# A change to a kernel

A Trainium2 kernel in Tile. Each change is traced through the code before it is run; then its result is given, and at the end why.

## The inputs

From the reference program:

~~~python
D_MODEL = 1024
BATCH = 1
SEQ = 512
DEPTH = 1
GRID_W = 64
CTX_LEN = 256
N_ADA = 6
DIFF_HEADS = 8
DIFF_DH = 64
Q_W = 2 * DIFF_HEADS * DIFF_DH
K_W = 2 * DIFF_HEADS * DIFF_DH
V_W = DIFF_HEADS * 2 * DIFF_DH
ATTN_OUT = V_W
Q_BLK = 128
ROPE_BASE = 10000.0
SGU_CHUNK = 128
SGU_GROUPS = 8
SGU_W = 1024
SGU_GROUP_W = SGU_W // SGU_GROUPS
Z_W = 2 * SGU_W
GATE_W = 2 * D_MODEL
IN_W = Q_W + K_W + V_W + Z_W + GATE_W
PEER_HEADS = 8
PEER_N_KEYS = 128
PEER_N_EXPERTS = PEER_N_KEYS * PEER_N_KEYS
PEER_TOPK = 16
PEER_PK_DIM = 128
PEER_Q_DIM = 2 * PEER_PK_DIM
PEER_BLK = 128
RMS_EPS = 1e-6
kernel_name = 'hybrid_diffattn_sgu_peer_dit_layer'
_drawn_inputs = setup_inputs
def setup_inputs(seed: int = 0) -> dict:
    key = jax.random.key(seed)
    ks = jax.random.split(key, 28)
    D = D_MODEL
    def nrm(k, shape, scale):
        return jax.random.normal(k, shape, jnp.float32) * scale
    return {
        'x': nrm(ks[0], (BATCH, SEQ, D), 1.0),
        'c': nrm(ks[1], (BATCH, D), 1.0),
        'ctx': nrm(ks[2], (BATCH, CTX_LEN, D), 1.0),
        'c_ctx': nrm(ks[3], (D,), 1.0),
        'w_ada': nrm(ks[4], (DEPTH, D, N_ADA * D), 0.2 * D ** -0.5),
        'b_ada': nrm(ks[5], (DEPTH, N_ADA * D), 0.02),
        'g_pre_mix': 1.0 + nrm(ks[6], (DEPTH, D), 0.02),
        'g_post_mix': 1.0 + nrm(ks[7], (DEPTH, D), 0.02),
        'g_pre_ffn': 1.0 + nrm(ks[8], (DEPTH, D), 0.02),
        'g_post_ffn': 1.0 + nrm(ks[9], (DEPTH, D), 0.02),
        'w_in': nrm(ks[10], (DEPTH, D, IN_W), D ** -0.5),
        'b_gate': nrm(ks[11], (DEPTH, GATE_W), 0.02),
        'lambda_q1': nrm(ks[12], (DEPTH, DIFF_DH), 0.1),
        'lambda_k1': nrm(ks[13], (DEPTH, DIFF_DH), 0.1),
        'lambda_q2': nrm(ks[14], (DEPTH, DIFF_DH), 0.1),
        'lambda_k2': nrm(ks[15], (DEPTH, DIFF_DH), 0.1),
        'subln_g': 1.0 + nrm(ks[16], (DEPTH, 2 * DIFF_DH), 0.02),
        'sgu_ln_g': 1.0 + nrm(ks[17], (DEPTH, SGU_W), 0.02),
        'sgu_ln_b': nrm(ks[18], (DEPTH, SGU_W), 0.02),
        'sgu_w': nrm(ks[19], (DEPTH, SGU_GROUPS, SGU_CHUNK, SGU_CHUNK), SGU_CHUNK ** -0.5),
        'sgu_b': 1.0 + nrm(ks[20], (DEPTH, SGU_GROUPS, SGU_CHUNK), 0.02),
        'w_branch_attn': nrm(ks[21], (DEPTH, ATTN_OUT, D), ATTN_OUT ** -0.5),
        'w_branch_sgu': nrm(ks[22], (DEPTH, SGU_W, D), SGU_W ** -0.5),
        'w_out': nrm(ks[23], (DEPTH, D, D), D ** -0.5),
        'peer_w_query': nrm(ks[24], (DEPTH, D, PEER_HEADS * PEER_Q_DIM), D ** -0.5),
        'peer_sub_keys': nrm(ks[25], (DEPTH, 2, PEER_N_KEYS, PEER_PK_DIM), PEER_PK_DIM ** -0.5),
        'peer_u': nrm(ks[26], (DEPTH, PEER_N_EXPERTS, D), D ** -0.5),
        'peer_v': nrm(ks[27], (DEPTH, PEER_N_EXPERTS, D), D ** -0.5),
    }
def setup_inputs(seed=0):
    import zlib
    import numpy as np
    out = dict(_drawn_inputs(seed))
    spreads = {}
    factors = {'g_pre_mix': 6.108,
     'g_post_mix': 7.556,
     'g_pre_ffn': 2.878,
     'g_post_ffn': 8.0,
     'b_gate': 8.0,
     'lambda_q1': 4.827,
     'lambda_k1': 2.951,
     'lambda_q2': 8.0,
     'lambda_k2': 4.675,
     'subln_g': 8.0,
     'sgu_ln_g': 8.0,
     'sgu_ln_b': 8.0,
     'sgu_b': 8.0}
    for name, (base, spread) in spreads.items():
        noise = np.random.default_rng([zlib.crc32(name.encode()), seed]).standard_normal(out[name].shape)
        drawn = base * np.exp(spread * noise) if base else spread * noise
        out[name] = __import__('jax').numpy.asarray(drawn.astype(out[name].dtype))
    for name, factor in factors.items():
        out[name] = (out[name] * factor).astype(out[name].dtype)
    return out
~~~

## The kernel

This version passes the check below. Parts that the changes do not touch are left out, as marked.

~~~python
import math
from collections import deque
from contextlib import ExitStack
import numpy as np
import concourse.bacc as bacc
import concourse.bass as bass
import concourse.tile as tile
from concourse import mybir
from concourse.bass_utils import run_bass_kernel_spmd
from concourse.masks import make_identity
F32 = mybir.dt.float32
F32R = mybir.dt.float32r
BF16 = mybir.dt.bfloat16
I32 = mybir.dt.int32
U32 = mybir.dt.uint32
AF = mybir.ActivationFunctionType
ALU = mybir.AluOpType
AX = mybir.AxisListType
PSUM = bass.MemoryType.PSUM
DRAM = bass.MemoryType.DRAM
P = 128
D = 1024
T = 512
NX = 256
NC_ = 8
NT = 4
GRID_W = 64
TOPK = 16
NH = 8
EPS = 1e-6
LAM_INIT = 0.8 - 0.6 * math.exp(0.0)
NEG = -3.0e38
C_GPM, C_GPOM, C_GPF, C_GPOF, C_ADA, C_GATE, C_SUB = 0, 8, 16, 24, 32, 80, 96
N_COLS = 97
R_C, R_CC, R_LNG, R_LNB, R_SB, R_LAM = 0, 1024, 2048, 3072, 4096, 5120
N_ROWS = 5376
IDX_V, IDX_K, IDX_Q, IDX_ZU, IDX_ZV = 0, 8, 16, 24, 32
IDX_GS, IDX_BS, IDX_GA, IDX_BA, IDX_OUT, IDX_QRY = 40, 48, 56, 64, 72, 80
N_W = 96
NA = 1
NB = NT - NA
TB = NB * P
AHEAD = 3
GCH = 8
NBLK = 128
SPILL = 74
def body(ctx, nc, tc, a, out):
    cp = ctx.enter_context(tc.tile_pool(name="cp", bufs=1))
    sm = ctx.enter_context(tc.tile_pool(name="sm", bufs=4))
    dp = ctx.enter_context(tc.tile_pool(name="dp", bufs=1, space=DRAM))
    wp = ctx.enter_context(tc.tile_pool(name="wp", bufs=3))
    fs = ctx.enter_context(ExitStack())
    fp = fs.enter_context(tc.tile_pool(name="fp", bufs=1))
    hs = ExitStack()
    hp_ = hs.enter_context(tc.tile_pool(name="hp", bufs=1))
    ident = cp.tile([P, P], F32, name="ident")
    make_identity(nc, ident)
    ones = cp.tile([P, P], F32, name="ones")
    nc.vector.memset(ones, 1.0)
    mhalf = cp.tile([P, 1], F32, name="mhalf")
    nc.vector.memset(mhalf, -0.5)
    cols = cp.tile([P, N_COLS], F32, name="cols")
    nc.sync.dma_start(cols, a["cols"])
    xnew_d = dp.tile([NT, P, D], F32, name="xnew_d")
    gS_d = dp.tile([SPILL, P, TB], F32, name="gS_d")
    G_d = dp.tile([NBLK // GCH, P, TB, GCH], F32, name="G_d")
    def rsqrt(o, x, scale, eps):
        n = o.shape[-1]
        nc.vector.tensor_scalar(o, x, scale, eps, op0=ALU.mult, op1=ALU.add)
        nc.gpsimd.tensor_tensor(o, o, mhalf.to_broadcast([P, n]), op=ALU.pow)
    def bcast_row(dst, off, n):
        nc.sync.dma_start(dst, a["rows"][:, off:off + n].to_broadcast([P, n]))
    U_START, U_QRY = (2, 0), ((1, 3), (1, 3))
    n_ahead = SPILL + AHEAD
    LAST = (4, 5, 6, 7, 0, 1, 2, 3)
    def plan():
        for kind in ("w", "w2"):
            for i in range(8):
                yield kind, IDX_V + i
        for j in range(NH):
            yield "w", IDX_Q + j
            yield "w", IDX_K + j
            if j:
                yield "w", IDX_ZU + j - 1
        yield "w", IDX_ZU + 7
        for n in range(5):
            yield "w", IDX_GS + n
        for i in range(8):
            yield "w", IDX_ZV + i
        for n in range(5, 8):
            yield "w", IDX_GS + n
        for n in range(4):
            yield "w", IDX_GA + n
        for n in range(8):
            yield "a", 16 + 2 * n
            yield "w", IDX_BS + n
            yield "a", 17 + 2 * n
        for n in range(4, 8):
            yield "w", IDX_GA + n
        for i, n in enumerate(LAST):
            yield "a", 32 + 2 * i
            yield "w", IDX_BA + n
            yield "a", 33 + 2 * i
        for i in range(8):
            yield "w", IDX_OUT + i
        us = iter(range(n_ahead))
        for k, kind in enumerate(("q", "w")):
            for _ in range(U_START[k]):
                yield "u", next(us)
            for i in range(16):
                yield kind, IDX_QRY + i
                if i % 4 in U_QRY[k]:
                    yield "u", next(us)
        for b in us:
            yield "u", b
        for b in range(NBLK):
            if b >= SPILL and b + AHEAD < NBLK:
                yield "u", b + AHEAD
            yield "v", b
    order = list(plan())
    place = {k: i for i, k in enumerate(order)}
    assert len(place) == len(order)
    on_pool = ({("u", b) for b in range(3, NBLK)} | {("v", b) for b in range(SPILL)} | {("w", IDX_V + i) for i in (1, 2, 3, 5, 6, 7)}
               | {("w", IDX_K + i) for i in range(16)} | {("w", IDX_QRY + i) for i in range(16)} | {("q", IDX_QRY + i) for i in range(0, 16, 2)})
    dest, ready, raws = {}, {}, {}
    RAWS, SPLITS = 4, 3
    state = {"load": 0, "split": 0}
    def w_load(i):
        kind, n = order[i]
        src = {"w": lambda: a["w"][n], "w2": lambda: a["w"][n], "q": lambda: a["w"][n], "a": lambda: a["wada"][n], "u": lambda: a["uT"][n],
               "v": lambda: a["uv"][n * P:(n + 1) * P, D:]}[kind]()
        r = wp.tile([P, D], F32, name="w_raw", tag="w_raw", bufs=RAWS)
        nc.sync.dma_start(r, src)
        raws[i] = r
    def w_split(i):
        r = raws.pop(i)
        if order[i][0] == "a":
            ready[i] = r
            return
        if order[i] in dest:
            hi, lo = dest[order[i]]
        else:
            hi = wp.tile([P, D], F32R, name="w_hi", tag="w_hi", bufs=3)
            lo = wp.tile([P, D], F32R, name="w_lo", tag="w_lo", bufs=3)
        nc.scalar.activation(hi, r, AF.Copy)
        eng = nc.gpsimd if order[i] in on_pool else nc.vector
        eng.tensor_tensor(lo, r, hi.bitcast(F32), op=ALU.subtract)
        ready[i] = (hi, lo)
    def w_ahead(loads, splits):
        while state["load"] < min(loads, len(order)):
            w_load(state["load"])
            state["load"] += 1
        while state["split"] < min(splits, len(order)):
            w_split(state["split"])
            state["split"] += 1
    def w_get(kind, n, splits=SPLITS):
        i = place[kind, n]
        w_ahead(i + RAWS, i + splits)
        return ready.pop(i)
    def mm3(ps, lh, ll, rh, rl, first, last):
        nc.tensor.matmul(ps, lh, rh, start=first, stop=False)
        nc.tensor.matmul(ps, lh, rl, start=False, stop=False)
        nc.tensor.matmul(ps, ll, rh, start=False, stop=last)
    hT = [hp_.tile([P, NC_, T], F32R, name=f"hT{k}") for k in range(2)]
    vnat = fp.tile([P, 6, D], F32, name="vnat", tag="big_a")
    zu_d = dp.tile([8, P, T], F32, name="zu_d")
    gs_d = dp.tile([5, P, T], F32, name="gs_d")
    ga_d = dp.tile([4, P, T], F32, name="ga_d")
    rc_d = dp.tile([1, NX], F32, name="rc_d")
    rows_d = dp.tile([4, D], F32, name="rows_d")
    mod = cp.tile([P, 2, 48], F32, name="mod")
    sil = [fp.tile([P, D], F32, name="sil0")]
    att = ExitStack()
    ap_ = att.enter_context(tc.tile_pool(name="attn1", bufs=1))
    hcT = [ap_.tile([P, NC_, NX], F32R, name=f"hcT{k}") for k in range(2)]
    ET = mybir.EngineType
    by_hand = {ET.Pool, ET.DVE, ET.Activation, ET.PE}
    with tc.manual_schedule(engines=by_hand), tc.tile_pool(name="st0", bufs=1) as s0, tc.tile_pool(name="st0w", bufs=4) as s0w:
        xT = s0.tile([P, NC_, T], F32, name="xT")
        cT = s0.tile([P, NC_, NX], F32, name="cT")
        for c in range(0, NC_, 2):
            nc.sync.dma_start(xT[:, c:c + 2], a["xT"][:, c:c + 2])
        sil.append(s0.tile([P, D], F32, name="sil1"))
        bcast_row(sil[0], R_C, D)
        sca = s0.tile([P, 2, 8], F32, name="sca")
        rb = [s0.tile([P, n], F32, name=f"rb{n}") for n in (T, NX)]
        ws, cn = {}, []
        def ada_load(c):
            for i in (8 + c, c):
                ws[i] = s0w.tile([P, D], F32, name="ada_w", bufs=8)
                nc.sync.dma_start(ws[i], a["wada"][i])
        ada_load(0)
        w_ahead(1, 0)
        ada_load(1)
        with tc.tile_pool(name="ps0", bufs=1, space=PSUM) as ps0:
            ssq = s0.tile([P, T], F32, name="ssq")
            for c in range(NC_):
                if c == 0:
                    nc.scalar.activation(ssq, xT[:, 0], AF.Square)
                    continue
                sq = s0w.tile([P, T], F32, name="sq", bufs=2)
                nc.scalar.activation(sq, xT[:, c], AF.Square)
                nc.vector.tensor_tensor(ssq, ssq, sq, op=ALU.add)
            pss = ps0.tile([P, NT], F32, name="pss")
            for i in range(NT):
                nc.tensor.matmul(pss[:, i:i + 1], ssq[:, i * P:i * P + P], ones[:, 0:1], start=True, stop=True)
            nc.scalar.activation(sil[0], sil[0], AF.Silu)
            rx = s0.tile([P, NT], F32, name="rx")
            nc.vector.tensor_scalar(rx, pss, 1.0 / D, EPS, op0=ALU.mult, op1=ALU.add)
            nc.gpsimd.tensor_tensor(rx, rx, mhalf.to_broadcast([P, NT]), op=ALU.pow)
            pr = ps0.tile([P, T], F32, name="prb")
            for i in range(NT):
                nc.tensor.matmul(pr[:, i * P:i * P + P], rx[:, i:i + 1].to_broadcast([P, P]), ident, start=True, stop=True)
            nc.scalar.activation(rb[0], pr, AF.Copy)
        def ctx_norm():
            rc = s0.tile([P, 2], F32, name="rc")
            for i in range(2):
                nc.scalar.activation(cn[i], cn[i], AF.Square, accum_out=rc[:, i:i + 1])
            rsqrt(rc, rc, 1.0 / D, EPS)
            nc.sync.dma_start(rc_d.rearrange("o (i p) -> p (o i)", p=P), rc)
            nc.sync.dma_start(rb[1], rc_d.to_broadcast([P, NX]))
            nc.scalar.activation(sil[1], sil[1], AF.Silu)
        def dots(c, k):
            for i in (8 + c, c):
                junk = s0w.tile([P, D], BF16, name="ada_j", bufs=1)
                nc.vector.scalar_tensor_tensor(junk, ws[i], 1.0, sil[k], op0=ALU.mult, op1=ALU.mult,
                                               accum_out=mod[:, k, i:i + 1])
            both = mod[:, k, c:16:8]
            nc.vector.tensor_tensor(both, both, cols[:, C_ADA + c:C_ADA + 16:8], op=ALU.add)
            nc.vector.scalar_tensor_tensor(sca[:, k, c:c + 1], mod[:, k, 8 + c:9 + c], 1.0, cols[:, C_GPM + c:C_GPM + c + 1],
                                           op0=ALU.add, op1=ALU.mult)
        def norm(c, k):
            nc.gpsimd.tensor_tensor((xT, cT)[k][:, c], (xT, cT)[k][:, c], rb[k], op=ALU.mult)
        def modulate(c, k):
            src, dst = ((xT, hT), (cT, hcT))[k]
            nc.scalar.activation(src[:, c], src[:, c], AF.Identity, bias=mod[:, k, c:c + 1], scale=sca[:, k, c:c + 1])
            nc.scalar.activation(dst[0][:, c], src[:, c], AF.Copy)
            nc.gpsimd.tensor_tensor(dst[1][:, c], src[:, c], dst[0][:, c].bitcast(F32), op=ALU.subtract)
        with tc.tile_pool(name="psv", bufs=1, space=PSUM) as psv:
            def v_part(kind, src, tiles, row0, ahead):
                pv = [psv.tile([P, 512], F32, name=f"pv{i}") for i in range(2 * tiles)]
                for c in range(NC_):
                    ahead(c)
                    wh, wl = w_get(kind, IDX_V + c)
                    for half in range(2):
                        r = slice(half * 512, half * 512 + 512)
                        for i in range(tiles):
# ... lines 248 to 250 left out
                            if c == NC_ - 1:
                                d = vnat[:, row0 + i, r]
                                if i % 2:
                                    nc.scalar.activation(d, p, AF.Copy)
                                else:
                                    nc.vector.tensor_copy(d, p)
            def ahead_x(c):
                if c == 0:
                    norm(0, 0)
                    dots(0, 0)
                    modulate(0, 0)
                    w_ahead(3, 1)
                    norm(1, 0)
                    bcast_row(sil[1], R_CC, D)
# ... lines 265 to 267 left out
                if c + 2 < NC_:
                    ada_load(c + 2)
                w_ahead(c + 4, 0)
                if c == 0:
                    nc.sync.dma_start(cT, a["ctxT"])
# ... lines 273 to 284 left out
                if c >= 1:
                    dots(c - 1, 1)
                w_ahead(c + 4, c + 3)
            def ahead_ctx(c):
                if c == 0:
                    norm(NC_ - 2, 1)
                    norm(NC_ - 1, 1)
                    modulate(NC_ - 3, 1)
                    modulate(NC_ - 2, 1)
                    dots(NC_ - 1, 1)
                    modulate(NC_ - 1, 1)
            v_part("w", hT, NT, 0, ahead_x)
            v_part("w2", hcT, 2, NT, ahead_ctx)
    onat = fp.tile([P, NT, D], F32, name="onat", tag="big_b")
    with att, tc.tile_pool(name="at1", bufs=1) as a1, tc.tile_pool(name="at2", bufs=2) as a2, \
            tc.tile_pool(name="pss", bufs=1, space=PSUM) as pss, \
            tc.tile_pool(name="psp", bufs=2, space=PSUM) as psp, tc.tile_pool(name="psb", bufs=1, space=PSUM) as psb:
        lamr = a1.tile([P, 256], F32, name="lamr")
        bcast_row(lamr, R_LAM, 256)
        ld = a1.tile([P, 64], F32, name="ld")
        le = a1.tile([P, 2], F32, name="le")
# ... lines 306 to 309 left out
        nlam = a1.tile([P, 1], F32, name="nlam")
        nc.vector.tensor_tensor(nlam, le[:, 1:2], le[:, 0:1], op=ALU.subtract)
        nc.vector.tensor_scalar_add(nlam, nlam, -LAM_INIT)
        ropeC = a1.tile([P, T], F32, name="ropeC")
        nc.sync.dma_start(ropeC, a["rope"][0])
        ropeS = a1.tile([P, T], F32, name="ropeS")
        nc.sync.dma_start(ropeS, a["rope"][1])
        ENG_QR = nc.gpsimd
        ENG_KR = nc.vector
        ENG_QL = nc.gpsimd
        ENG_KL = nc.vector
# ... lines 321 to 323 left out
        def hi_lo(hi, lo, src, eng=nc.vector):
            nc.scalar.activation(hi, src, AF.Copy)
            eng.tensor_tensor(lo, src, hi.bitcast(F32), op=ALU.subtract)
        def proj(j):
            ks[j] = a2.tile([P, 2, 2, T + NX], F32R, name="ks")
            for part in (2, 0, 1):
                if part != 1:
                    wh, wl = w_get("w", (IDX_K, None, IDX_Q)[part] + j)
                src, n = (hcT, NX) if part == 1 else (hT, T)
                ps = psp.tile([P, 512], F32, name="ps_proj")
                for c in range(NC_):
# ... lines 335 to 342 left out
                raw = a2.tile([P, T], F32, name="rp_raw")
                nc.scalar.activation(raw, ps, AF.Copy)
                sw = a2.tile([P, T], F32, name="rp_sw", bufs=1)
                nc.vector.stream_shuffle(sw, raw, [(k + 16) % 32 for k in range(32)])
                (ENG_QR if part else ENG_KR).tensor_tensor(raw, raw, ropeC, op=ALU.mult)
                nc.vector.tensor_tensor(sw, sw, ropeS, op=ALU.mult)
                nc.vector.tensor_tensor(raw, raw, sw, op=ALU.add)
                raws_[j, part] = raw
                yield n / T
        def parts(j, part, ps):
# ... lines 353 to 363 left out
            qs[j] = a2.tile([P, 2, T], F32R, name="qs")
            ql = a2.tile([P, T], F32R, name="ql", bufs=1)
# ... lines 366 to 369 left out
        def plain(w, dst):
            wh, wl = w_get("w", w)
            ps = psp.tile([P, 512], F32, name="ps_proj")
            for c in range(NC_):
                w = slice(c * P, c * P + P)
                mm3(ps, wh[:, w], wl[:, w], hT[0][:, c], hT[1][:, c], c == 0, c == NC_ - 1)
            o = a2.tile([P, T], F32, name="plain")
            nc.scalar.activation(o, ps, AF.Copy)
            nc.sync.dma_start(dst, o)
        plains = [(IDX_ZU + g, zu_d[g]) for g in range(8)] + [(IDX_GS + n, gs_d[n]) for n in range(5)]
        def scores(j, t):
            ps = pss.tile([P, 2, T + NX], F32, name="ps_s")
# ... lines 382 to 387 left out
            mx = sm.tile([P, 2], F32, name="mx")
            nc.vector.reduce_max(mx, ps, axis=AX.X)
            nc.vector.tensor_scalar_mul(mx, mx, -0.125)
            E = a2.tile([P, 2, T + NX], F32, name="E")
            z = sm.tile([P, 2], F32, name="z", bufs=10)
# ... lines 393 to 395 left out
            rz = sm.tile([P, 2], F32, name="rz", bufs=10)
            nc.vector.reciprocal(rz, z)
            w = sm.tile([P, 1], F32, name="wz")
# ... lines 399 to 402 left out
        def av_t(j, t, E, rz):
            pt = psb.tile([P, 6, P], F32, name="ps_t", bufs=1)
            for k in range(6):
                nc.tensor.transpose(pt[:, k], E[:, 0, k * P:k * P + P], ident)
            aT = a2.tile([P, 6, P], F32, name="aT")
            nc.scalar.activation(aT[:, 0:3], pt[:, 0:3], AF.Copy)
            nc.vector.tensor_copy(aT[:, 3:6], pt[:, 3:6])
            return j, t, aT, rz
        def av(j, t, aT, rz):
            if t == 0:
                st["o"] = psb.tile([P, NT, P], F32, name="ps_o", bufs=1)
                st["ss"] = sm.tile([P, NT], F32, name="o_ss", bufs=2)
                st["rz"] = sm.tile([P, NT], F32, name="o_rz", bufs=2)
# ... lines 416 to 419 left out
            junk = a2.tile([P, P], F32, name="o_j")
            nc.scalar.activation(junk, po[:, t], AF.Square, scale=rz[:, 0:1], accum_out=st["ss"][:, t:t + 1])
            if t == NT - 1:
                r = sm.tile([P, NT], F32, name="o_r", bufs=2)
# ... lines 424 to 432 left out
        AV_AT = 1.4
        PER = 6.6
        prev = None
        for j in range(NH):
            units = proj(j + 1) if j + 1 < NH else iter(())
            for t in range(NT):
                cur = (j, t) + scores(j, t)
# ... lines 440 to 461 left out
    mg = [fp.tile([P, NC_, T], F32R, name="mg0", tag="big_a"), None]
    with tc.tile_pool(name="sg1", bufs=1) as s1, tc.tile_pool(name="sg2", bufs=2) as s2:
        vln = s1.tile([P, NT, D], F32, name="vln", tag="x16")
        lng = s1.tile([P, D], F32, name="lng")
        lnb = s1.tile([P, D], F32, name="lnb")
        sgb = s1.tile([P, 8, P], F32, name="sgb")
        wsT = s1.tile([P, 8, P], F32, name="wsT")
        big = [s1.tile([P, NC_, T], F32R, name=f"sT{k}", tag=f"big{k}") for k in range(2)]
        with tc.tile_pool(name="pz", bufs=1, space=PSUM) as pzp, tc.tile_pool(name="pu", bufs=2, space=PSUM) as pu:
            us = {}
            def z_u(g):
                us[g] = s2.tile([P, T], F32, name="u_g", bufs=3)
                nc.sync.dma_start(us[g], zu_d[g])
                nc.scalar.activation(us[g], us[g], AF.Gelu)
            LN_POOL = 0
            ZU = 2
            zs = s1.tile([P, NT, 2], F32, name="zs")
            for half in range(2):
                pz = [pzp.tile([P, 512], F32, name=f"pz{t}") for t in range(NT)]
# ... lines 481 to 499 left out
            for t in range(NT):
                v = vln[:, t]
                s = sm.tile([P, 1], F32, name="ln_s")
                nc.vector.tensor_tensor(s, zs[:, t, 0:1], zs[:, t, 1:2], op=ALU.add)
                nc.vector.tensor_scalar_mul(s, s, -1.0 / D)
                junk = s2.tile([P, D], BF16, name="ln_j", bufs=1)
                ss = sm.tile([P, 1], F32, name="ln_ss")
                nc.scalar.activation(junk, v, AF.Square, bias=s, accum_out=ss)
                rsqrt(ss, ss, 1.0 / D, 1e-5)
                nc.vector.tensor_scalar(v, v, s, ss, op0=ALU.add, op1=ALU.mult)
                (nc.gpsimd if t < LN_POOL else nc.vector).tensor_tensor(v, v, lng, op=ALU.mult)
                nc.vector.tensor_tensor(v, v, lnb, op=ALU.add)
            gates = {}
            def product(w, src, name):
                wh, wl = w_get("w", w)
                pg = pu.tile([P, T], F32, name=name)
                for c in range(NC_):
                    w = slice(c * P, c * P + P)
                    mm3(pg, wh[:, w], wl[:, w], src[0][:, c], src[1][:, c], c == 0, c == NC_ - 1)
                return pg
            def gate_logits(k, n, away=None):
                pg = product((IDX_GS, IDX_GA)[k] + n, hT, "ps_g")
                g = gates[k, n] = s2.tile([P, T], F32, name="gate", bufs=6)
                nc.scalar.activation(g, pg, AF.Copy)
                if away is not None:
                    nc.sync.dma_start(away, gates.pop((k, n)))
            def gate(k, n, away):
                if (k, n) not in gates:
                    gates[k, n] = s2.tile([P, T], F32, name="gate", bufs=6)
                    nc.sync.dma_start(gates[k, n], away[n])
                b = C_GATE + 8 * (1 - k) + n
                nc.scalar.activation(gates[k, n], gates[k, n], AF.Sigmoid, bias=cols[:, b:b + 1])
                return gates.pop((k, n))
            def mix(g):
                u = us.pop(g)
                pm = pu.tile([P, NT, P], F32, name="ps_m")
                for t in range(NT):
                    nc.tensor.matmul(pm[:, t], vln[:, t, g * P:g * P + P], wsT[:, g], start=True, stop=True)
                m = s2.tile([P, NT, P], F32, name="m_g", bufs=1)
                nc.vector.tensor_tensor(m, pm, sgb[:, g:g + 1].to_broadcast([P, NT, P]), op=ALU.add)
                mf = m.rearrange("p a b -> p (a b)")
                nc.vector.tensor_tensor(mf, mf, u, op=ALU.mult)
                nc.scalar.activation(big[0][:, g], mf, AF.Copy)
                nc.vector.tensor_tensor(big[1][:, g], mf, big[0][:, g].bitcast(F32), op=ALU.subtract)
            for n in range(5, 8):
                gate_logits(0, n)
            for g in range(8):
                mix(g)
                if g + ZU < 8:
                    z_u(g + ZU)
                if g % 2:
                    gate_logits(1, g // 2, ga_d[g // 2])
            msgu = s1.tile([P, NC_, T], F32, name="msgu", tag="x16")
            def ada_late(i):
                w = w_get("a", i)
                junk = s2.tile([P, D], BF16, name="ln_j", bufs=1)
                nc.vector.scalar_tensor_tensor(junk, w, 1.0, sil[0], op0=ALU.mult, op1=ALU.mult,
                                               accum_out=mod[:, 0, i:i + 1])
            for n in range(8):
                ada_late(16 + 2 * n)
                g = gate(0, n, gs_d)
                py = product(IDX_BS + n, big, "ps_m")
                nc.vector.tensor_tensor(msgu[:, n], py, g, op=ALU.mult)
                ada_late(17 + 2 * n)
            oT = [s1.tile([P, NC_, T], F32R, name=f"oT{k}", tag=f"big{k}") for k in range(2)]
            subg = s1.tile([P, 1], F32, name="subg")
            nc.vector.tensor_scalar_mul(subg, cols[:, C_SUB:C_SUB + 1], 1.0 - LAM_INIT)
            for j in range(NH):
                po = pu.tile([P, T], F32, name="ps_ot", tag="ps_m")
                for t in range(NT):
                    nc.tensor.transpose(po[:, t * P:t * P + P], onat[:, t, j * P:j * P + P], ident)
                nc.scalar.activation(oT[0][:, j], po, AF.Copy, scale=subg)
                nc.vector.scalar_tensor_tensor(oT[1][:, j], po, subg, oT[0][:, j].bitcast(F32),
                                               op0=ALU.mult, op1=ALU.subtract)
                if j % 2:
                    gate_logits(1, 4 + j // 2)
            mg[1] = fp.tile([P, NC_, T], F32R, name="mg1", tag="big_b")
            for i, n in enumerate(LAST):
                ada_late(32 + 2 * i)
                g = gate(1, n, ga_d)
                py = product(IDX_BA + n, oT, "ps_m")
                ada_late(33 + 2 * i)
                nc.vector.tensor_tensor(g, py, g, op=ALU.mult)
                nc.vector.tensor_tensor(g, g, msgu[:, n], op=ALU.add)
                nc.scalar.activation(mg[0][:, n], g, AF.Copy)
                nc.vector.tensor_tensor(mg[1][:, n], g, mg[0][:, n].bitcast(F32), op=ALU.subtract)
            m = mod[:, 0]
            nc.vector.tensor_tensor(m[:, 16:], m[:, 16:], cols[:, C_ADA + 16:C_ADA + 48], op=ALU.add)
            nc.vector.tensor_tensor(m[:, 16:24], m[:, 16:24], cols[:, C_GPOM:C_GPOM + 8], op=ALU.mult)
            nc.vector.scalar_tensor_tensor(m[:, 32:40], m[:, 32:40], 1.0, cols[:, C_GPF:C_GPF + 8],
                                           op0=ALU.add, op1=ALU.mult)
            nc.vector.tensor_tensor(m[:, 40:48], m[:, 40:48], cols[:, C_GPOF:C_GPOF + 8], op=ALU.mult)
            pm = pu.tile([32, P], F32, name="pm_rows", tag="ps_m")
            nc.tensor.transpose(pm, m[:, 16:48], ident)
            mrow = s2.tile([32, P], F32, name="mrow", bufs=1)
            nc.scalar.activation(mrow, pm, AF.Copy)
            nc.sync.dma_start(rows_d.rearrange("k (c p) -> (k c) p", p=P), mrow)
    hs.close()
    late = ctx.enter_context(tc.tile_pool(name="late", bufs=1, side="right"))
    h2B = [late.tile([P, NC_, TB], F32R, name=f"h2B{k}") for k in range(2)]
    h2A = [late.tile([P, D], F32, name=f"h2A{t}") for t in range(NA)]
    eidx = late.tile([P, NA, P], I32, name="eidx")
    gate = late.tile([P, NT, P], F32, name="gate")
    psu = ctx.enter_context(tc.tile_pool(name="psu", bufs=2, space=PSUM))
    ctx.enter_context(tc.manual_schedule(engines=by_hand))
    with tc.tile_pool(name="o1", bufs=1) as o1, tc.tile_pool(name="o2", bufs=2) as o2:
        rowt = {}
        for i, k in enumerate(("gg1", "sh2", "gsc2")):
            t = o1.tile([P, D], F32, name=f"row_{k}")
            nc.sync.dma_start(t, rows_d[i:i + 1].to_broadcast([P, D]))
            rowt[k] = t
        RING = 2
        for c in range(RING, NC_):
            dest["w", IDX_OUT + c] = [o1.tile([P, D], F32R, name=f"wo{c}{k}") for k in range(2)]
        with tc.tile_pool(name="py", bufs=1, space=PSUM) as pyp:
            y, xt, yn, ss = {}, {}, {}, {}
            wo = []
            def product_y(c, tiles):
                wh, wl = wo[c]
                for t in tiles:
                    q = slice(t * P, t * P + P)
                    for half in range(2):
                        r = slice(half * 512, half * 512 + 512)
                        mm3(y[t][:, r], mg[0][:, c, q], mg[1][:, c, q], wh[:, r], wl[:, r], c == 0, c == NC_ - 1)
            def norm_y(t):
                xt[t] = o2.tile([P, D], F32, name="x_nat")
                nc.sync.dma_start(xt[t], a["x"][t])
                yn[t] = o2.tile([P, D], F32, name="yn", bufs=NB) if t < NB else h2A[t - NB]
                r1 = sm.tile([P, 1], F32, name="r1")
                nc.scalar.activation(yn[t], y[t], AF.Square, accum_out=r1)
                rsqrt(r1, r1, 1.0 / D, EPS)
                nc.vector.scalar_tensor_tensor(yn[t], y.pop(t), r1, rowt["gg1"], op0=ALU.mult, op1=ALU.mult)
            def x_new(t):
                nc.vector.tensor_tensor(xt[t], xt[t], yn[t], op=ALU.add)
                nc.sync.dma_start(xnew_d[t], xt[t])
                ss[t] = sm.tile([P, 1], F32, name="ss2")
                nc.scalar.activation(yn[t], xt[t], AF.Square, accum_out=ss[t])
                rsqrt(ss[t], ss[t], 1.0 / D, EPS)
            def norm_h2(t):
                nc.vector.scalar_tensor_tensor(yn[t], xt[t], ss[t], rowt["gsc2"], op0=ALU.mult, op1=ALU.mult)
                nc.vector.tensor_tensor(yn[t], yn[t], rowt["sh2"], op=ALU.add)
            def turn_h2(t):
                pt = pyp.tile([P, NC_, P], F32, name="ps_h2t", tag="py1" if t < 2 else "py2")
                for c in range(NC_):
                    nc.tensor.transpose(pt[:, c], yn[t][:, c * P:c * P + P], ident)
                q = slice(t * P, t * P + P)
                nc.scalar.activation(h2B[0][:, :, q], pt, AF.Copy)
                nc.vector.tensor_tensor(h2B[1][:, :, q], pt, h2B[0][:, :, q].bitcast(F32), op=ALU.subtract)
            for t in range(2):
                y[t] = pyp.tile([P, D], F32, name=f"py{t}")
            for c in range(NC_):
                wo.append(w_get("w", IDX_OUT + c, 2 if c == NC_ - 1 else SPLITS))
                product_y(c, range(2))
            for t in range(2):
                norm_y(t)
                x_new(t)
            for t in range(2, NT):
                y[t] = pyp.tile([P, D], F32, name="py2" if t == 2 else "py3", tag=f"py{2 if t == 2 else 0}")
                for c in range(NC_):
                    product_y(c, [t])
                if t == 2:
                    norm_h2(0)
                    norm_h2(1)
                    norm_y(2)
                    x_new(2)
                    norm_h2(2)
            for t in range(NB):
                turn_h2(t)
            norm_y(NT - 1)
            x_new(NT - 1)
            norm_h2(NT - 1)
    fs.close()
    ring = ctx.enter_context(tc.tile_pool(name="ring", bufs=AHEAD + 2))
    ge = ctx.enter_context(tc.tile_pool(name="ge", bufs=1))
    acc = [ge.tile([P, D], F32, name=f"acc{t}") for t in range(NA)]
    def u_pass(b):
        wh, wl = w_get("u", b)
        ps = psu.tile([P, TB], F32, name="ps_u")
        for c in range(NC_):
            w = slice(c * P, c * P + P)
            mm3(ps, wh[:, w], wl[:, w], h2B[0][:, c], h2B[1][:, c], c == 0, c == NC_ - 1)
        g = ring.tile([P, TB], F32, name="gS")
        nc.scalar.activation(g, ps, AF.Gelu)
        if b < SPILL:
            nc.sync.dma_start(gS_d[b], g)
            return None
        return g
    def gelu_back(b):
        if gS[b] is None:
            gS[b] = ring.tile([P, TB], F32, name="gS")
            nc.sync.dma_start(gS[b], gS_d[b])
    LEAD = 3
    ADV_Q = (2.2, 4.4)
    PICKS_G, PICKS_V = 0.2, 0.26
    RESERVE = 0
    UA = 1
    UB = 1
    G_TO = 42
    G_FROM = 12
    steps = [(t, k) for t in range(NB, NT) for k in range(P)]
    n_steps = len(steps)
    coming, pend = [], [None]
    def fetch(t, k):
        g = ge.tile([P, 2 * D], F32, name="uv", bufs=LEAD + 2)
        nc.gpsimd.indirect_dma_start(out=g, out_offset=None, in_=a["uv"],
                                     in_offset=bass.IndirectOffsetOnAxis(ap=eidx[:, t - NB, k:k + 1], axis=0))
        return t, k, g
    def activate(t, k, g):
        act = sm.tile([P, 1], F32, name="act")
        junk = ge.tile([P, D], BF16, name="dj")
        nc.vector.scalar_tensor_tensor(junk, g[:, :D], 1.0, h2A[t - NB], op0=ALU.mult, op1=ALU.mult, accum_out=act)
        nc.scalar.activation(act, act, AF.Gelu)
        nc.vector.tensor_tensor(act, act, gate[:, t, k:k + 1], op=ALU.mult)
        return t, k, g, act
    def accumulate(t, k, g, act):
        if k == 0:
            nc.vector.tensor_scalar_mul(acc[t - NB], g[:, D:], act)
        else:
            nc.vector.scalar_tensor_tensor(acc[t - NB], g[:, D:], act, acc[t - NB], op0=ALU.mult, op1=ALU.add)
    def gather_step():
        if pend[0] is not None:
            accumulate(*pend[0])
            pend[0] = None
        if len(coming) == LEAD or (coming and not steps):
            pend[0] = activate(*coming.pop(0))
        if steps:
            coming.append(fetch(*steps.pop(0)))
    def gather_to(share):
        while steps and n_steps - len(steps) < n_steps * share:
            gather_step()
    gS = {}
    with tc.tile_pool(name="k1", bufs=1, side="right") as k1:
        iota_i = k1.tile([P, P], I32, name="iota_i")
        nc.gpsimd.iota(iota_i, pattern=[[1, P]], base=0, channel_multiplier=0)
        iota = k1.tile([P, P], F32, name="iota")
        nc.vector.tensor_copy(iota, iota_i)
        iota16 = iota[:, :TOPK]
        keysT = k1.tile([P, 2, P], F32, name="keysT")
        nc.sync.dma_start(keysT, a["keysT"])
        val = [k1.tile([P, 16, TOPK], F32, name=f"val{t}") for t in range(NT)]
        idx = [k1.tile([P, 16, TOPK], U32, name=f"idx{t}") for t in range(NT)]
        rq = [k1.tile([P, 16], F32, name=f"rq{t}") for t in range(NT)]
        S = {}
        def top16(v, ix, src, n):
            rp = k1.tile([P, P], F32, name="rp", bufs=2)
            nc.vector.max(v[:, 0:8], src)
            nc.vector.match_replace(rp[:, :n], v[:, 0:8], src, NEG)
            nc.vector.max(v[:, 8:16], rp[:, :n])
            nc.vector.max_index(ix[:, 0:8], v[:, 0:8], src)
            nc.vector.max_index(ix[:, 8:16], v[:, 8:16], rp[:, :n])
        def sides(n, t):
            s = S.pop((n, t))
            for i in range(4):
                top16(val[t][:, n * 4 + i], idx[t][:, n * 4 + i], s[:, i], P)
                yield 1.1
        def merge(t, pool, ef):
            v = val[t].rearrange("p (h s) k -> p h s k", s=2)
            nc.vector.tensor_tensor(val[t], val[t], rq[t].unsqueeze(2).to_broadcast([P, 16, TOPK]), op=ALU.mult)
            cand = k1.tile([P, NH, 112], F32, name="cand")
            for lo, n0, n1, o in ((0, 4, 16, 0), (4, 12, 4, 64)):
                nc.vector.tensor_tensor(
                    cand[:, :, o:o + n0 * n1].rearrange("p h (i j) -> p h i j", j=n1),
                    v[:, :, 0, lo:lo + n0].unsqueeze(3).to_broadcast([P, NH, n0, n1]),
                    v[:, :, 1, 0:n1].unsqueeze(2).to_broadcast([P, NH, n0, n1]), op=ALU.add)
            yield 1.5
            best = k1.tile([P, NH, TOPK], F32, name="best")
            pos = k1.tile([P, NH, TOPK], U32, name="pos")
# ... lines 767 to 771 left out
            ij = k1.tile([P, 2, NH, TOPK], F32, name="ij")
            t0 = k1.tile([P, NH, TOPK], U32, name="t0")
            t1 = k1.tile([P, NH, TOPK], F32, name="t1")
# ... lines 775 to 784 left out
            idxf = k1.tile([P, 16, TOPK], F32, name="idxf")
# ... lines 786 to 788 left out
            for p in range(2):
                for hh in range(0, NH, 4):
                    eq = pool.tile([P, 4, TOPK, TOPK], F32, name="eq", bufs=1)
# ... lines 792 to 798 left out
                if p == 0:
                    z = sm.tile([P, NH], F32, name="gz")
# ... lines 801 to 804 left out
            if t >= NB:
                e = k1.tile([P, NH, TOPK], F32, name="e")
# ... lines 807 to 810 left out
        def next_u():
            if nu[0] < n_ahead:
                gS[nu[0]] = u_pass(nu[0])
                nu[0] += 1
        efs, done = {}, set()
        todo = deque(), deque()
        def rest(t):
            efs[t] = k1.tile([P, 2, NH, TOPK], F32, name="ef", bufs=2)
            yield from merge(t, k1, efs[t])
            done.add(t)
        def advance(us):
            while us > 0 and any(todo):
                q = todo[0] or todo[1]
                d = next(q[0], None)
                if d is None:
                    q.popleft()
                else:
                    us -= d
            return any(todo)
        with tc.tile_pool(name="pq", bufs=1, space=PSUM) as pq, \
                tc.tile_pool(name="kq", bufs=2, side="right") as k2:
            for _ in range(U_START[0]):
                next_u()
            hA = [[k2.tile([P, NC_, P], F32R, name=f"hA{t}{k}", bufs=1) for k in range(2)] for t in range(NA)]
            for t in range(NA):
                for half in range(2):
                    pT = pq.tile([P, 4, P], F32, name="ps_qT")
# ... lines 838 to 843 left out
            def h2T(k, c, t):
                return h2B[k][:, c, t * P:t * P + P] if t < NB else hA[t - NB][k][:, c]
            def scores_of(n, qn, tiles):
                ready_q = None
                for t in tiles + [None]:
                    if ready_q is not None:
                        u, qT = ready_q
                        psc = pq.tile([P, 4, P], F32, name="ps_sc")
                        for i in range(4):
                            nc.tensor.matmul(psc[:, i], qT[:, i], keysT[:, i % 2], start=True, stop=True)
                        S[n, u] = k1.tile([P, 4, P], F32, name="S", bufs=6)
# ... lines 855 to 858 left out
                    if t is not None:
                        pT = pq.tile([P, 4, P], F32, name="ps_qT")
                        for i in range(4):
                            nc.tensor.transpose(pT[:, i], qn[t][:, i], ident)
                        qT = k2.tile([P, 4, P], F32, name="qT")
                        nc.scalar.activation(qT, pT, AF.Copy)
                        ready_q = t, qT
                        for i in range(4):
                            junk = k2.tile([P, P], F32, name=f"qj{i % 2}", bufs=1)
# ... lines 868 to 874 left out
            for k, (kind, tiles) in enumerate((("q", [NB, 0]), ("w", [1, 2]))):
                for n in range(4):
                    ps = {t: pq.tile([P, 512], F32, name=f"ps_q{i}{n % 2}") for i, t in enumerate(tiles)}
# ... lines 878 to 889 left out
                    for t in tiles:
                        qn[t] = k2.tile([P, 4, P], F32, name="qn", bufs=4)
# ... lines 892 to 896 left out
        with tc.tile_pool(name="pg", bufs=3, space=PSUM) as pgp, tc.tile_pool(name="k2", bufs=2, side="right") as k2:
            stg = {}
            pks, oas, obs = {}, {}, {}
            def picks_of(t):
                while t not in pks:
                    while t not in done:
                        advance(1.0)
                    ef = efs.pop(t)
                    pt = pgp.tile([P, 3, P], F32, name="ps_pk", bufs=1)
                    for k in range(2):
                        nc.tensor.transpose(pt[:, k], ef[:, k].rearrange("p h k -> p (h k)"), ident)
                    nc.tensor.transpose(pt[:, 2], gate[:, t], ident)
                    pks[t] = k2.tile([P, 3, P], F32, name="pk")
                    nc.scalar.activation(pks[t], pt, AF.Copy)
                return pks[t]
            def one_hots_a(t, o, part):
                if part == 0:
                    pk = picks_of(t)
                    oas[t, o] = k2.tile([P, 8, P], F32, name="oh_a", bufs=3)
                    nc.gpsimd.tensor_tensor(oas[t, o], pk[:, 1, o * 8:o * 8 + 8].unsqueeze(2).to_broadcast([P, 8, P]),
                                            iota.unsqueeze(1).to_broadcast([P, 8, P]), op=ALU.subtract)
                else:
                    oa = oas[t, o]
                    nc.scalar.activation(oa, oa, AF.Square)
                    nc.scalar.activation(oa, oa, AF.Relu, scale=-1.0, bias=ones[:, 0:1])
            def one_hots_b(t, o):
                t0 = o * 8
                pk = picks_of(t)
                ob = obs[t, o] = k2.tile([P, 8, P], F32, name="oh_b")
                for i in range(8):
                    nc.vector.tensor_scalar(ob[:, i], iota, pk[:, 0, t0 + i:t0 + i + 1], pk[:, 2, t0 + i:t0 + i + 1],
                                            op0=ALU.is_equal, op1=ALU.mult)
            def gate_matrix(t, o):
                oa, ob = oas.pop((t, o)), obs.pop((t, o))
                if o % 2 == 0:
                    stg[0] = k2.tile([P, NBLK // GCH, 16, GCH], F32, name="stg")
                for q in range(2):
                    pG = pgp.tile([P, 4, P], F32, name="ps_G")
# ... lines 935 to 956 left out
            for i, (t, o) in enumerate(batches):
# ... lines 958 to 967 left out
                if i >= G_FROM:
                    gather_to(PICKS_G * (i + 1 - G_FROM) / (G_TO - G_FROM) if i < G_TO else 0)
            advance(1000.0)
            while nu[0] < n_ahead:
                next_u()
    with tc.tile_pool(name="e1", bufs=2, side="right") as e1, \
            tc.tile_pool(name="po", bufs=1, space=PSUM) as pop:
        gg2 = e1.tile([P, D], F32, name="gg2", bufs=1)
        def finish(t, src, xn):
            ss = sm.tile([P, 2], F32, name="ss3")
            junk = e1.tile([P, D], BF16, name="dj2", bufs=1)
# ... lines 979 to 981 left out
            r = sm.tile([P, 1], F32, name="r3")
            nc.vector.tensor_tensor(r, ss[:, 0:1], ss[:, 1:2], op=ALU.add)
            rsqrt(r, r, 1.0 / D, EPS)
            o = e1.tile([P, D], F32, name="fin")
# ... lines 986 to 989 left out
        def x_back(t):
            xn = e1.tile([P, D], F32, name="xne", bufs=NT)
            nc.sync.dma_start(xn, xnew_d[t])
            return xn
        po = [pop.tile([P, D], F32, name=f"po{t}") for t in range(NB)]
        Gc = {}
        def g_load(c):
            if c < NBLK // GCH:
                Gc[c] = e1.tile([P, TB, GCH], F32, name="Gc")
                nc.sync.dma_start(Gc[c], G_d[c])
        def a_parts(b):
            at = e1.tile([P, TB], F32, name="at")
            nc.vector.tensor_tensor(at, gS.pop(b), Gc[b // GCH][:, :, b % GCH], op=ALU.mult)
            ah = e1.tile([P, TB], F32R, name="ah", bufs=3)
            nc.scalar.activation(ah, at, AF.Copy)
            al = e1.tile([P, TB], F32R, name="al", bufs=3)
            nc.vector.tensor_tensor(al, at, ah.bitcast(F32), op=ALU.subtract)
            return ah, al
        def v_pass(b, wh, wl, ah, al, ts, halves=range(2)):
            for t in ts:
                q = slice(t * P, t * P + P)
                for half in halves:
                    r = slice(half * 512, half * 512 + 512)
                    mm3(po[t][:, r], ah[:, q], al[:, q], wh[:, r], wl[:, r], b == 0, b == NBLK - 1)
        TAIL, tail = 2, []
        for b in range(NBLK):
            if b >= SPILL and b + AHEAD < NBLK:
                gS[b + AHEAD] = u_pass(b + AHEAD)
            if b == 0:
                gelu_back(0)
                g_load(0)
                parts = a_parts(0)
            if b + 2 < NBLK:
                gelu_back(b + 2)
            nxt = None
            if b + 1 < NBLK:
                if (b + 1) % GCH == 0:
                    g_load((b + 1) // GCH)
# ... lines 1028 to 1031 left out
            parts = nxt
            if b == NBLK // 2:
                nc.sync.dma_start(gg2, rows_d[3:4].to_broadcast([P, D]))
            if b < NBLK - TAIL:
                v_pass(b, *w_get("v", b), ah, al, range(NB))
            else:
                tail.append((b, *w_get("v", b), ah, al))
            if b < SPILL:
                gather_to(PICKS_G + PICKS_V * (b - 3) / (SPILL - 4))
            else:
                gather_to(PICKS_G + PICKS_V + (1 - PICKS_G - PICKS_V) * (b + 1 - SPILL) / (NBLK - SPILL - 7))
            if not steps:
                gather_step()
# ... lines 1045 to 1054 left out
def rope_tables():
# ... lines 1056 to 1060 left out
    for p in range(P):
        pos = rows if (p % 64) < 32 else cols
        ang = (pos * inv[p % 16]).astype(f)
        tab[0, p] = np.cos(ang)
        s = np.sin(ang)
        tab[1, p] = -s if (p % 32) < 16 else s
    return tab
def kernel(x, c, ctx, c_ctx, w_ada, b_ada, g_pre_mix, g_post_mix, g_pre_ffn, g_post_ffn,
# ... lines 1069 to 1071 left out
    A = np.asarray
    x, ctx = A(x)[0], A(ctx)[0]
    w_in, w_out = A(w_in)[0], A(w_out)[0]
    def col(v):
        return A(v).reshape(-1, P).T
    def coltiles(w):
        n = w.shape[1] // P
        return w.reshape(8, P, n, P).transpose(2, 1, 0, 3).reshape(n, P, D)
    def rowhalves(w):
        n = w.shape[1] // 512
        return w.reshape(4, 2, P, n, 512).transpose(3, 0, 2, 1, 4).reshape(4 * n, P, D)
# ... lines 1083 to 1088 left out
    ins = {
# ... lines 1090 to 1101 left out
        "keysT": A(peer_sub_keys)[0].transpose(2, 0, 1),
        "uT": A(peer_u)[0].reshape(NBLK, P, NC_, P).transpose(0, 3, 2, 1).reshape(NBLK, P, D),
        "uv": np.concatenate([A(peer_u)[0], A(peer_v)[0]], axis=1),
    }
    nc = bacc.Bacc("TRN2", target_bir_lowering=False, num_devices=1)
    arrays, aps = {}, {}
    for name, arr in ins.items():
        arr = np.ascontiguousarray(arr)
        arrays["in_" + name] = arr
        aps[name] = nc.dram_tensor("in_" + name, arr.shape, mybir.dt.from_np(arr.dtype), kind="ExternalInput").ap()
    o = nc.dram_tensor("out_0", (NT, P, D), F32, kind="ExternalOutput").ap()
# ... lines 1113 to 1117 left out
~~~

## The check

Each version is built for the chip and then run in the instruction-level simulator with its race detector on. The run must end, and the outputs must be finite and agree with the reference within bounds. A version can fail by a data race, a semaphore race, a deadlock, NaN or inf, wrong values, a read of memory that it has not written, or a refusal by the build. The simulator fills memory that was never written with NaN and refuses most reads of bytes that still belong to an earlier tile. Tile gives a tile its slot at its first write; tiles of one tag take their slots in the order in which the code first writes them, while other ready work may be reordered; a deadlock over slots is found when the kernel is built.

## Change 1, to the kernel above

~~~diff
--- before.py
+++ after.py
@@ -120,7 +120,7 @@
     order = list(plan())
     place = {k: i for i, k in enumerate(order)}
     assert len(place) == len(order)
-    on_pool = ({("u", b) for b in range(3, NBLK)} | {("v", b) for b in range(SPILL)} | {("w", IDX_V + i) for i in (1, 2, 3, 5, 6, 7)}
+    on_pool = ({("u", b) for b in range(1, NBLK)} | {("v", b) for b in range(SPILL)} | {("w", IDX_V + i) for i in (1, 2, 3, 5, 6, 7)}
                | {("w", IDX_K + i) for i in range(16)} | {("w", IDX_QRY + i) for i in range(16)} | {("q", IDX_QRY + i) for i in range(0, 16, 2)})
     dest, ready, raws = {}, {}, {}
     RAWS, SPLITS = 4, 3
@@ -663,6 +663,7 @@
                     norm_y(2)
                     x_new(2)
                     norm_h2(2)
+            w_ahead(place["u", 2] + RAWS, place["u", 2] + 1)
             for t in range(NB):
                 turn_h2(t)
             norm_y(NT - 1)
~~~

### Trace

1. The diff, hunk by hunk.
 - Hunk 1: `on_pool` now holds ("u", 1) and ("u", 2) as well. Their `lo` subtraction moves from VectorE to GpSimd. It touches `w_raw`, `w_hi`, `w_lo`.
 - Hunk 2: `w_ahead(place["u", 2] + RAWS, place["u", 2] + 1)` is added before the `turn_h2` loop. It touches tags `w_raw` (4 slots), `w_hi` and `w_lo` (3 slots each), and `state`.

2. Hunk 1, operand legality. The instruction is `eng.tensor_tensor(lo, r, hi.bitcast(F32), op=ALU.subtract)`, with all three tiles from `wp`, which is SBUF. The Trainium skill's PSUM page bars GpSimd from PSUM only. u3 onward already takes this form. `r` comes from `w_load`, `hi` from the activation two lines earlier. No unwritten byte is read.

3. Indices for hunk 2. Let p = place["w", IDX_OUT+7]. `plan()` next yields, with `U_START[0] = 2`: u0 at p+1, u1 at p+2. Then the "q" loop gives q0 at p+3, q1 at p+4, and since 1 is in `U_QRY[0] = (1, 3)`, u2 at p+5. After that come q2 at p+6, q3 at p+7, u3 at p+8. So place["u", 2] = p+5, and the call is `w_ahead(p+9, p+6)`: loads through p+8, splits through p+5.

4. State before the call. The last `w_get` in this block is `w_get("w", IDX_OUT + 7, 2)`, which runs `w_ahead(p+4, p+2)`. Loaded: through q0 (p+3). Split: through u0 (p+1). The added call therefore loads p+4 to p+8 and splits u1, q0, q1, u2.

5. Raw slots. Load p+4 takes the slot of p (OUT+7, already split) and p+5 takes that of u0 (already split). Load p+6 takes that of u1, whose split is traced only after all loads. Could this lock on its own? `by_hand` lists Pool, DVE, Activation and PE, so SP is not held to hand order. The p+6 DMA waits for u1's split, and that split needs u1's raw data, already requested. The same holds for p+7 and p+8 behind q0 and q1. No cycle arises here by itself; p+8 depends on q1's split.

6. Slots of `w_hi`. `dest` covers OUT+2 to OUT+7, so only OUT+0 and OUT+1 take ring tiles, and u0 takes the third. With `bufs=3`:
 - u1 takes OUT+0's slot. Its readers are `product_y` matmuls, the last of them at t=3, traced before the call.
 - q0 takes OUT+1's slot, freed by the same matmuls.
 - q1 is next and needs u0's slot.
 - u2 after it needs u1's slot.

7. Do OUT+0 and OUT+1 really free up? y[3] uses tag `py0`, released by `norm_y(0)`, which precedes the call. Those matmuls can finish, so u1 and q0 are split.

8. Who frees u0's `w_hi`? Its matmul readers are in `u_pass(0)`: `mm3(ps, wh[:, w], wl[:, w], h2B[0][:, c], h2B[1][:, c], ...)`. That is first reached by `next_u()` in the later `U_START[0]` loop. It reads `h2B`, written in `turn_h2` by `nc.scalar.activation(h2B[0][:, :, q], pt, AF.Copy)`.

9. Could that ACT write go ahead of q1's split? The split begins with `nc.scalar.activation(hi, r, AF.Copy)`. `ctx.enter_context(tc.manual_schedule(engines=by_hand))` was entered before this block and includes Activation, so ACT keeps code order. The split stands before all `turn_h2` activations. The Trainium skill's PSUM page also calls the ScalarE queue strict FIFO.

10. The cycle: ACT's q1 `w_hi` write waits for release of u0's `w_hi`; release waits for PE's `u_pass(0)`; those matmuls wait for `h2B[0]`; that write sits behind q1's split on ACT. No alternative slot exists, and this depends on no timing.

11. Compare the normal depth: `w_get("u", 0)` splits to p+4 exclusive, hence u0, u1, q0: exactly three live pairs. The added call asks for five (u0, u1, q0, q1, u2) with no intervening consumer. The count agrees with `SPLITS = 3` as the passing limit.

12. Remaining places. `w_lo` repeats the same shortage on DVE (q1 is odd in kind "q", so not in `on_pool`). `ready` entries and later `w_get` calls stay consistent, because `state` only advances. SBUF space does not grow, as no `bufs` changes. The left-out parts of `scores_of` and the query loop come after the stuck write and cannot free u0 earlier than the `h2B` write.

13. Weighing. Hunk 1 raises no fault. Hunk 2 asks a ring of three for a fourth tile while the first tile's readers stand behind the request on ACT. It holds on every schedule, and a slot deadlock is found at build, before any value or race is examined. The forecast is a deadlock.

Verdict before the run: it deadlocks (chance of passing: 3 in 100).

### Result

The version deadlocked.

~~~text
DeadlockException: Deadlock detected!
Tile w_hi_5633 (needed by I-5635, InstActivation from kernel.py::145) is waiting for a slot of tag 'w_hi' (without tag= or offset=, a tile's tag is its name) of pool 'wp' (bufs=3); all of that tag's slots are held by w_hi_5439, w_hi_5625, w_hi_5629.
Tile ps_h2t_5652 (needed by I-5653, InstMatmult from kernel.py::644) is waiting for a slot of tag 'py1' of pool 'py' (bufs=1); all of that tag's slots are held by ps_h2t_5641.
Tile w_raw_5623 (needed by I-5624, InstDMACopy from kernel.py::133) is waiting for a slot of tag 'w_raw' (without tag= or offset=, a tile's tag is its name) of pool 'wp' (bufs=4); all of that tag's slots are held by w_raw_5615, w_raw_5617, w_raw_5619, w_raw_5621.
If the tiles on a line above must be live at the same time, raise bufs= for their tag or give some of them another tag.
  line 1114, in kernel: with tile.TileContext(nc) as tc, ExitStack() as es:
~~~

## Trying a fix

Step 10 found this fault: w_hi_5633 is q1's tile, and the holders 5439, 5625 and 5629 are u0, u1 and q0. The ps_h2t_5652 and w_raw_5623 lines follow from the same block. The repair stops the early splits at q0.

~~~diff
--- before.py
+++ after.py
@@ -664,5 +664,5 @@
                     x_new(2)
                     norm_h2(2)
-            w_ahead(place["u", 2] + RAWS, place["u", 2] + 1)
+            w_ahead(place["u", 0] + RAWS, place["u", 0] + SPLITS)
             for t in range(NB):
                 turn_h2(t)
~~~

With u0 at p+1, the call loads through p+4 and splits through p+3. That leaves u0, u1 and q0 in the ring of three; the OUT+0 and OUT+1 slots they need are freed by matmuls traced earlier. `w_get("u", 0)` would request the same depth. The remaining risk is ACT, Pool or PE order around the t=3 product, but `py0` is released by `norm_y(0)` before it. Both `on_pool` additions stay, and no pool grows. Chance of passing: 93 in 100.

The patched version passed the check.

The run confirms that splits ending at q0 build and pass the whole check; the patched version was not run on a chip. The patch cures the slot fault and adds no order that the change did not already ask for. u1 and q0 are still split before the `turn_h2` loop, and both `on_pool` additions stay. Given up are the early splits of q1 and u2 and the early loads past q1. `w_lo` is mended by the same line.

## Why change 1 failed

A ring slot is freed only after its tile's last access, here by its last reader. Once the ring is full, a prefetch may not ask for a further tile if that reader depends on work that stands behind the prefetched tile's own write on a hand-ordered engine. The rule comes from the code and the message. The kernel before the change had no call there: its next split came with `w_get("u", 0)`, after the `h2B` writes, and stopped at three live pairs.

On a chip. The build stops while the instructions are being ordered, so no program exists and nothing reaches a chip.

The trace in hindsight. The forecast was right. Step 10 decided it, resting on the slot count of step 6, the late reader of step 8 and the ScalarE order of step 9. The result also bears on step 5: the load at p+8 does wait behind q1's split, a consequence and no separate lock. Step 12's `w_lo` shortage is not reported, since q1's `lo` comes after the stuck `hi`; the patched version lacks it, because its call splits only u1 and q0. No deciding step rested on left-out lines.

To carry over. When a prefetch is called early, count the live tiles of its ring, those that the call asks for included. If they exceed the ring, check whether the readers of the tile whose slot is needed wait, directly or through other engines, for work that a hand-ordered engine does only after the prefetch's own write.
